# A change to a kernel

A Trainium2 kernel in Tile. Each change is traced through the code before it is run; then its result is given, and at the end why.

## The inputs

From the reference program:

~~~python
D_MODEL = 1024
BATCH = 1
SEQ = 512
DEPTH = 1
POOL_WINDOWS = (2, 4, 8, 16)
POOL_GROUPS = len(POOL_WINDOWS)
POOL_GROUP_W = 128
POOL_W = POOL_GROUPS * POOL_GROUP_W
N_HEADS = 8
HEAD_DIM = 64
N_KV_GROUPS = 2
HEADS_PER_GROUP = N_HEADS // N_KV_GROUPS
ATTN_W = N_HEADS * HEAD_DIM
KV_W = N_KV_GROUPS * HEAD_DIM
N_KV_SLOTS = 6
N_NSA_BRANCHES = 3
CMP_BLOCK = 32
CMP_STRIDE = 16
CMP_HIDDEN = 128
SEL_BLOCK = 64
N_SELECT = 16
WINDOW = 512
QUERY_CHUNK = 16
ROPE_THETA = 500000.0
ROT_DIM = HEAD_DIM // 4
N_MERGE = 2
D_FF = 2816
CONV_WIDTH = 3
IN_W = POOL_W + ATTN_W + N_KV_SLOTS * KV_W + N_HEADS * N_NSA_BRANCHES + N_MERGE * D_MODEL
RMS_EPS = 1e-6
NEG_INF = -1e30
SEL_FORCE = 1e9
kernel_name = "hybrid_pool_nsa_convffn"
_drawn_inputs = setup_inputs
def setup_inputs(seed: int = 0) -> dict:
    key = jax.random.key(seed)
    ks = jax.random.split(key, 20)
    f32 = jnp.float32
    def nrm(k, shape, s):
        return jax.random.normal(k, shape, f32) * s
    x = jax.random.normal(ks[0], (BATCH, SEQ, D_MODEL), f32)
    offsets = jax.random.randint(ks[1], (BATCH, 1), 0, 4096, dtype=jnp.int32)
    positions = (jnp.arange(SEQ, dtype=jnp.int32)[None, :] + offsets).astype(jnp.int32)
    return {
        "x": x,
        "positions": positions,
        "mix_norm_g": 1.0 + nrm(ks[2], (DEPTH, D_MODEL), 0.05),
        "w_in": nrm(ks[3], (DEPTH, D_MODEL, IN_W), D_MODEL ** -0.5),
        "q_norm_g": 1.0 + nrm(ks[4], (DEPTH, HEAD_DIM), 0.05),
        "k_norm_g": 1.0 + nrm(ks[5], (DEPTH, 3, HEAD_DIM), 0.05),
        "cmp_pe": nrm(ks[6], (DEPTH, 2, CMP_BLOCK, HEAD_DIM), 0.1),
        "cmp_w1": nrm(ks[7], (DEPTH, 2, CMP_BLOCK, HEAD_DIM, CMP_HIDDEN), (CMP_BLOCK * HEAD_DIM) ** -0.5),
        "cmp_w2": nrm(ks[8], (DEPTH, 2, CMP_HIDDEN, HEAD_DIM), CMP_HIDDEN ** -0.5),
        "pool_w": nrm(ks[9], (DEPTH, POOL_GROUPS, POOL_GROUP_W, POOL_GROUP_W), POOL_GROUP_W ** -0.5),
        "pool_scale": 1.0 + nrm(ks[10], (DEPTH, POOL_W), 0.1),
        "w_pool_out": nrm(ks[11], (DEPTH, POOL_W, D_MODEL), POOL_W ** -0.5),
        "w_nsa_out": nrm(ks[12], (DEPTH, ATTN_W, D_MODEL), ATTN_W ** -0.5),
        "w_out": nrm(ks[13], (DEPTH, D_MODEL, D_MODEL), D_MODEL ** -0.5),
        "ffn_norm_g": 1.0 + nrm(ks[14], (DEPTH, D_MODEL), 0.05),
        "w_up": nrm(ks[15], (DEPTH, D_MODEL, 2 * D_FF), D_MODEL ** -0.5),
        "conv_w": nrm(ks[16], (DEPTH, CONV_WIDTH, D_FF), CONV_WIDTH ** -0.5),
        "conv_b": nrm(ks[17], (DEPTH, D_FF), 0.01),
        "w_down": nrm(ks[18], (DEPTH, D_FF, D_MODEL), D_FF ** -0.5),
    }
def setup_inputs(seed=0):
    import zlib
    import numpy as np
    out = dict(_drawn_inputs(seed))
    spreads = {}
    factors = {'q_norm_g': 8.0, 'k_norm_g': 8.0, 'cmp_pe': 4.043, 'conv_b': 8.0}
    for name, (base, spread) in spreads.items():
        noise = np.random.default_rng([zlib.crc32(name.encode()), seed]).standard_normal(out[name].shape)
        drawn = base * np.exp(spread * noise) if base else spread * noise
        out[name] = jnp.asarray(drawn.astype(out[name].dtype))
    for name, factor in factors.items():
        out[name] = (out[name] * factor).astype(out[name].dtype)
    return out
~~~

## The kernel

This version passes the check below. Parts that the changes do not touch are left out, as marked.

~~~python
import math
from contextlib import ExitStack
import concourse.bass as bass
import concourse.tile as tile
from concourse import mybir
from concourse._compat import with_exitstack
F32 = mybir.dt.float32
F32R = mybir.dt.float32r
I32 = mybir.dt.int32
AF = mybir.ActivationFunctionType
ALU = mybir.AluOpType
AX = mybir.AxisListType.X
P = 128
T = 512
NT = 4
D = 1024
KD = 8
H = 8
DH = 64
NB = 31
FF = 2816
KF = 22
EPS = 1e-6
BIG = 1e30
INV = [1.0, 0.1939227432012558, 0.03760603070259094, 0.007292664609849453,
       0.0014142135623842478, 0.00027424818836152554, 5.3182957344688475e-05,
       1.0313385246263351e-05]
MAGIC = 12582912.0
TWO_PI_1 = 6.28125
TWO_PI_2 = 0.0019350051879882812
TWO_PI_3 = 3.019916e-07
PAR = {}
# ... lines 33 to 37 left out
NPAR = _o
CST = {}
# ... lines 40 to 43 left out
NCST = _o
@with_exitstack
def hybrid_layer(ctx: ExitStack, tc: tile.TileContext, xT, pos, par, cst, poolw, w1, wa, wb, wf,
                 wpo, wno, wout, wup, wdn, out):
    nc = tc.nc
    PE, ACT, DVE, POOL, SP = nc.tensor, nc.scalar, nc.vector, nc.gpsimd, nc.sync
    const = ctx.enter_context(tc.tile_pool(name="const", bufs=1))
    wpool = ctx.enter_context(tc.tile_pool(name="wpool", bufs=2))
    pages = ctx.enter_context(tc.tile_pool(name="pages", bufs=71))
    psmm = ctx.enter_context(tc.tile_pool(name="psmm", bufs=2, space=bass.MemoryType.PSUM,
                                          reuse_waits="tile"))
    ctx.enter_context(tc.manual_schedule())
    def page(name, shape=(P, T), dt=F32):
        return pages.tile(list(shape), dt, name=name, tag="pg")
    def f32(ap):
        return ap.bitcast(F32)
    chunks, place, loaded = [], {}, {}
    state = {"dma": 0, "split": 0}
    RAW = 3
    def add_chunk(key, ap, width, lo_engine="v"):
        place[key] = len(chunks)
        chunks.append((ap, width, lo_engine))
    def load_to(n):
        while state["dma"] < min(n, len(chunks)):
            i = state["dma"]
            ap, width, _ = chunks[i]
            raw = wpool.tile([P, 1120], F32, name="wraw", bufs=RAW)
            SP.dma_start(raw[:, :width], ap)
            loaded[i] = [raw]
            state["dma"] += 1
    def split_to(n):
        while state["split"] < min(n, len(chunks)):
            i = state["split"]
            load_to(i + 1)
            _, width, lo_engine = chunks[i]
            raw = loaded[i][0]
            hi = wpool.tile([P, 1120], F32R, name="whi")
            lo = wpool.tile([P, 1120], F32R, name="wlo")
            ACT.activation(hi[:, :width], raw[:, :width], AF.Copy)
            eng = DVE if lo_engine == "v" else POOL
            eng.tensor_sub(lo[:, :width], raw[:, :width], f32(hi[:, :width]))
            loaded[i] = [None, hi, lo]
            state["split"] += 1
    def weights(key):
        i = place[key]
        split_to(i + 2)
        load_to(i + 2 + RAW)
        return loaded[i][1], loaded[i][2]
    for k in range(KD):
        add_chunk(("a", k), wa[k], 768)
    for c in range(2):
        add_chunk(("b", c), wb[c].rearrange("p k n -> p (k n)"), 1120)
    NAMES = ["kc", "vc"] + [("u", i) for i in range(4)]
    for i, n in enumerate(NAMES):
        add_chunk(n, wf[i].rearrange("p k n -> p (k n)"), 1024)
    for f in range(8):
        add_chunk(("gp", f), wf[6 + f].rearrange("p k n -> p (k n)"), 1024, "p")
        if f % 2 == 0:
            add_chunk(("po", f // 2), wpo[f // 2].rearrange("p a k n -> p (a k n)"), 1024, "p")
    for f in range(8):
        add_chunk(("gn", f), wf[14 + f].rearrange("p k n -> p (k n)"), 1024, "p")
    for f in range(4):
        add_chunk(("no", f), wno[f].rearrange("p a k n -> p (a k n)"), 1024)
    for f in range(8):
        add_chunk(("out", f), wout[f].rearrange("p k n -> p (k n)"), 1024)
    for f in range(KF):
        add_chunk(("upg", f), wup[f, 0].rearrange("p k n -> p (k n)"), 1024)
        add_chunk(("upv", f), wup[f, 1].rearrange("p k n -> p (k n)"), 1024)
    for f in range(8):
        for c, (k0, k1) in enumerate(((0, 8), (8, 16), (16, 22))):
            add_chunk(("dn", f, c), wdn[f, :, k0:k1, :].rearrange("p k n -> p (k n)"), (k1 - k0) * P)
    def mm3_steps(ps, wh, wl, xh, xl, k0, k1, koff=0, nk=None):
        nk = k1 if nk is None else nk
        for k in range(k0, k1):
            a, b = wh[:, (k - koff) * P:(k - koff + 1) * P], wl[:, (k - koff) * P:(k - koff + 1) * P]
            PE.matmul(ps, a, xh[k], start=(k == 0), stop=False)
            PE.matmul(ps, a, xl[k], start=False, stop=False)
            PE.matmul(ps, b, xh[k], start=False, stop=(k == nk - 1))
            yield 3
    def mm3(*a, **kw):
        for _ in mm3_steps(*a, **kw):
            pass
    fill_queue, credit = [], [0.0]
    def fill(n):
        credit[0] += n
        while credit[0] > 0 and fill_queue:
            try:
                credit[0] -= next(fill_queue[0])
            except StopIteration:
                fill_queue.pop(0)
        if not fill_queue:
            credit[0] = 0.0
    def rsqrt(dst, v, tmp):
        s = [v.shape[0]] + list(v.shape[1:])
        y, a = dst, tmp
        DVE.tensor_copy(a, v.bitcast(I32))
        DVE.tensor_scalar(y.bitcast(I32), a, -0.5, 1597463007.0, op0=ALU.mult, op1=ALU.add)
        for _ in range(3):
            DVE.scalar_tensor_tensor(a, y, -0.5, y, op0=ALU.mult, op1=ALU.mult)
            DVE.tensor_mul(a, a, v)
            DVE.scalar_tensor_tensor(y, a, 1.5, y, op0=ALU.add, op1=ALU.mult)
    cs = const.tile([P, NCST], F32, name="cs")
    pr = const.tile([P, NPAR], F32, name="pr")
    ps_i = const.tile([P, 5], I32, name="ps_i")
    ACT.dma_start(pr, par)
    ACT.dma_start(cs, cst)
    ACT.dma_start(ps_i, pos)
    def C(n):
        return cs[:, CST[n][0]:CST[n][1]]
    def R(n):
        return pr[:, PAR[n][0]:PAR[n][1]]
    ident = C("ident")
    mask = C("mask").rearrange("p (a b) -> p a b", a=NT)
    cmask = C("cmask").rearrange("p (a b) -> p a b", a=NT)
    recip = C("recip").rearrange("p (a b) -> p a b", a=NT)
    ng = R("ng").rearrange("p (a b) -> p a b", a=4)
    convw = R("convw").rearrange("p (a b) -> p a b", a=KF)
    pe = R("pe").rearrange("p (a b) -> p a b", a=2)
    w2 = R("w2").rearrange("p (a b) -> p a b", a=2)
    ones = const.tile([P, P], F32, name="ones")
    POOL.memset(ones, 1.0)
    xr, xh, xl = [None] * KD, [None] * KD, [None] * KD
    acc = page("acc")
    def load_x(k):
        xr[k] = page("xr")
        SP.dma_start(xr[k], xT[k])
    load_x(0)
    load_to(1)
    load_x(1)
    load_to(2)
    lp = ctx.enter_context(tc.tile_pool(name="lp", bufs=1))
    early = ctx.enter_context(ExitStack())
    ep = early.enter_context(tc.tile_pool(name="early", bufs=1))
    pse = ctx.enter_context(ExitStack())
    psa = pse.enter_context(tc.tile_pool(name="psa", bufs=1, space=bass.MemoryType.PSUM,
                                         reuse_waits="tile"))
    psq = [psa.tile([P, 512], F32, name=f"psq{t}") for t in range(NT)]
    psk = [psa.tile([P, 2, 256], F32, name=f"psk{t}") for t in range(2)]
    posf = ep.tile([P, 5], F32, name="posf")
    DVE.tensor_copy(posf, ps_i)
    ang = ep.tile([P, 8, 5, 8], F32, name="ang")
    A, KQ, KH, KL = (ang[:, i] for i in range(4))
    inv = C("inv")
    DVE.tensor_mul(A, posf[:, :, None].to_broadcast([P, 5, 8]), inv[:, None, :].to_broadcast([P, 5, 8]))
    DVE.tensor_scalar(KQ, A, 1.0 / (2.0 * math.pi), MAGIC, op0=ALU.mult, op1=ALU.add)
    DVE.tensor_scalar_add(KQ, KQ, -MAGIC)
    DVE.tensor_scalar(KH, KQ, MAGIC * 4096.0, -MAGIC * 4096.0, op0=ALU.add, op1=ALU.add)
    DVE.tensor_sub(KL, KQ, KH)
    for c in (TWO_PI_1, TWO_PI_2, TWO_PI_3):
        for kk in (KH, KL):
            DVE.scalar_tensor_tensor(A, kk, -c, A, op0=ALU.mult, op1=ALU.add)
    lim = 3.1415925
    DVE.tensor_scalar(A, A, lim, -lim, op0=ALU.min, op1=ALU.max)
    rope = const.tile([P, 2, 5, 2, 8], F32, name="rope")
    ACT.activation(rope[:, 1, :, 1], A, AF.Sin)
    DVE.scalar_tensor_tensor(KQ, A, -1.0, A, op0=ALU.mult, op1=ALU.max)
    DVE.tensor_scalar(KQ, KQ, -1.0, math.pi / 2, op0=ALU.mult, op1=ALU.add)
    ACT.activation(rope[:, 0, :, 0], KQ, AF.Sin)
    DVE.tensor_copy(rope[:, 0, :, 1], rope[:, 0, :, 0])
    DVE.tensor_scalar_mul(rope[:, 1, :, 0], rope[:, 1, :, 1], -1.0)
    gq = ep.tile([P, DH], F32, name="gq")
    DVE.tensor_scalar_mul(gq, ng[:, 0], -0.125)
    mixg = R("mixg")
    for k in range(KD):
        if k >= 1 and k + 1 < KD:
            load_x(k + 1)
        xh[k] = page("xh", dt=F32R)
        xl[k] = page("xl", dt=F32R)
        ACT.activation(xh[k], xr[k], AF.Copy, scale=mixg[:, k:k + 1])
        DVE.scalar_tensor_tensor(xl[k], xr[k], mixg[:, k:k + 1], f32(xh[k]), op0=ALU.mult,
                                 op1=ALU.subtract)
        split_to(k + 1)
        load_to(k + 3)
        if k == 0:
            ACT.activation(acc, xr[k], AF.Square)
        else:
            sq = page("sq")
            ACT.activation(sq, xr[k], AF.Square)
            POOL.tensor_add(acc, acc, sq)
        _, wh, wl = loaded[place["a", k]]
        for a, b, s, e in ((xh, wh, k == 0, False), (xl, wh, False, False), (xh, wl, False, k == KD - 1)):
            for t in range(NT):
                st = a[k][:, t * P:(t + 1) * P]
                PE.matmul(psq[t], st, b[:, 0:512], start=s, stop=e)
                PE.matmul(psk[t // 2][:, t % 2], st, b[:, 512:768], start=s and t % 2 == 0, stop=e,
                          skip_group_check=True)
    weights(("b", 0))
    small = ep.tile([P, 6, 48], F32, name="small")
    rstd = const.tile([P, NT], F32, name="rstd")
    def norm_rstd(acc_tile, dst, pool):
        pt = pool.tile([P, 512], F32, name="mm")
        for t in range(NT):
            PE.matmul(pt[:, t:t + 1], acc_tile[:, t * P:(t + 1) * P], ones[:, 0:1], start=True, stop=True)
        v = const.tile([P, 2, NT], F32, name="nrv")
        DVE.tensor_scalar(v[:, 0], pt[:, 0:NT], 1.0 / D, EPS, op0=ALU.mult, op1=ALU.add)
        rsqrt(dst, v[:, 0], v[:, 1])
    def bcast_rstd(col, dst, pool):
        dg = page("diag", (P, NT, P))
        for t in range(NT):
            DVE.tensor_scalar_mul(dg[:, t], ident, col[:, t:t + 1])
        pt = pool.tile([P, 512], F32, name="mm")
        for t in range(NT):
            PE.matmul(pt[:, t * P:(t + 1) * P], ones, dg[:, t], start=True, stop=True)
        ACT.activation(dst, pt, AF.Copy)
    norm_rstd(acc, rstd, psmm)
    rhalf = const.tile([P, NT], F32, name="rhalf")
    DVE.tensor_scalar_mul(rhalf, rstd, 0.5)
    rb = const.tile([P, T], F32, name="rb")
    qk, ss = [None] * NT, small[:, 0].rearrange("p (t h) -> p t h", t=NT)
    def qk_out(t):
        x = ep.tile([P, 12, DH], F32, name=f"qk{t}")
        qk[t] = x
        xf = x.rearrange("p h d -> p (h d)")
        ACT.activation(xf[:, 0:512], psq[t], AF.Copy, scale=rstd[:, t:t + 1])
        ACT.activation(xf[:, 512:768], psk[t // 2][:, t % 2], AF.Copy, scale=rstd[:, t:t + 1])
        s = ep.tile([P, 12, DH], F32, name="sqk")
        ACT.activation(s, x, AF.Square)
        DVE.tensor_reduce(ss[:, t], s, axis=AX, op=ALU.add)
    vv, gates = [None] * NT, const.tile([P, NT, 24], F32, name="gates")
    pb = {}
    def proj_b(t):
        pt = psmm.tile([P, 512], F32, name="mm")
        pb[t] = pt
        for k in range(KD):
            wh, wl = (w[:, (k % 4) * 280:(k % 4 + 1) * 280] for w in loaded[place["b", k // 4]][1:])
            tk = slice(t * P, (t + 1) * P)
            PE.matmul(pt[:, :280], xh[k][:, tk], wh, start=(k == 0), stop=False)
            PE.matmul(pt[:, :280], xh[k][:, tk], wl, start=False, stop=False)
            PE.matmul(pt[:, :280], xl[k][:, tk], wh, start=False, stop=(k == KD - 1))
    def proj_b_out(t):
        pt = pb[t]
        v = page("vv", (P, 4, 2, DH), F32R)
        pv = pt[:, 0:256].rearrange("p (a d) -> p a d", a=4)
        ACT.activation(v[:, :, 0], pv, AF.Copy, scale=rstd[:, t:t + 1])
        DVE.scalar_tensor_tensor(v[:, :, 1], pv, rstd[:, t:t + 1], f32(v[:, :, 0]), op0=ALU.mult,
                                 op1=ALU.subtract)
        ACT.activation(gates[:, t], pt[:, 256:280], AF.Tanh, scale=rhalf[:, t:t + 1])
        vv[t] = v
    def rope_on(x, tmp, idx, n):
        np_ = x.shape[0]
        ct = rope[:np_, 0, idx].rearrange("p a b -> p (a b)")
        for o, i in ((0, 1), (1, 0)):
            DVE.tensor_mul(tmp[:, :, o * 8:(o + 1) * 8], x[:, :, i * 8:(i + 1) * 8],
                           rope[:np_, 1, idx, o][:, None, :].to_broadcast([np_, n, 8]))
        DVE.tensor_mul(x[:, :, 0:16], x[:, :, 0:16], ct[:, None, :].to_broadcast([np_, n, 16]))
        DVE.tensor_add(x[:, :, 0:16], x[:, :, 0:16], tmp)
    var, rs, tmp48 = small[:, 1], small[:, 2], small[:, 3]
    rs_t = rs.rearrange("p (t h) -> p t h", t=NT)
    QT = {}
    KT = {}
    split_q = {}
    def qk_norm(t):
        x = qk[t]
        DVE.tensor_mul(x, x, rs_t[:, t][:, :, None].to_broadcast([P, 12, DH]))
        POOL.tensor_mul(x[:, 8:12].rearrange("p (b g) d -> p b g d", b=2),
                        x[:, 8:12].rearrange("p (b g) d -> p b g d", b=2),
                        ng[:, 2:4][:, :, None, :].to_broadcast([P, 2, 2, DH]))
        DVE.tensor_mul(x[:, 0:8], x[:, 0:8], gq[:, None, :].to_broadcast([P, 8, DH]))
        tmp = ep.tile([P, 12, 16], F32, name="rt", bufs=2)
        rope_on(x, tmp, t, 12)
        qs = [page("qs", (P, 4, 2, DH), F32R) for _ in range(2)]
        ks = [page("ks", (P, 4, 2, DH), F32R) for _ in range(2)]
        for g in range(2):
            xg = x[:, 4 * g:4 * g + 4]
            ACT.activation(qs[g][:, :, 0], xg, AF.Copy)
            DVE.tensor_sub(qs[g][:, :, 1], xg, f32(qs[g][:, :, 0]))
        kx = x[:, 8:12][:, :, None, :].to_broadcast([P, 4, 2, DH])
        ACT.activation(ks[0], kx, AF.Copy)
        DVE.tensor_sub(ks[1], kx, f32(ks[0]))
        split_q[t] = (qs, ks)
    def qk_transpose(t):
        qs, ks = split_q[t]
        for g in range(2):
            pt = psl.tile([P, 4, P], F32, name="tr")
            for i in range(4):
                PE.transpose(pt[:, i], f32(qs[g][:, i].rearrange("p a d -> p (a d)")), ident)
            QT[g, t] = page("qt", (P, 4, P), F32R)
            ACT.activation(QT[g, t], pt, AF.Copy)
        for s in range(2):
            pt = psl.tile([P, 2, 2, P], F32, name="tr")
            for g in range(2):
                for b in range(2):
                    PE.transpose(pt[:, g, b], f32(ks[s][:, 2 * b + g].rearrange("p a d -> p (a d)")), ident)
            KT[s, t] = page("kt", (P, 2, 2, P), F32R)
            ACT.activation(KT[s, t], pt, AF.Copy)
    w1t = []
    for i in range(2):
        w = [page("w1") for _ in range(4)]
        for j in range(4):
            SP.dma_start(w[j].rearrange("p (a b) -> p a b", a=4), w1[i, :, 4 * j:4 * j + 4])
        w1t.append(w)
    pw = page("pw", (P, 4, P))
    SP.dma_start(pw, poolw)
    def feature_tile(key):
        wh, wl = weights(key)
        pt = psmm.tile([P, 512], F32, name="mm")
        yield from mm3_steps(pt, wh, wl, xh, xl, 0, KD)
        return pt
    KC = {}
    def cmp_in(i, key):
        pt = yield from feature_tile(key)
        kc = page("kc", (P, 2, 256))
        for g in range(2):
            for par_ in range(2):
                DVE.tensor_mul(kc[par_ * 64:(par_ + 1) * 64, g],
                               pt[g * 64:(g + 1) * 64, par_::2], rb[g * 64:(g + 1) * 64, par_::2])
        KC[i] = kc
    UB = [page("ypl%d" % i, dt=F32R) for i in range(8)]
# ... lines 352 to 354 left out
    def pool_in(gi):
        w = 2 << gi
        pt = yield from feature_tile(("u", gi))
        u = page("u")
        DVE.tensor_mul(u, pt, rb)
        src = u
        for lvl in range(gi + 1):
            sh = 1 << lvl
            dst = page("ps")
            POOL.tensor_copy(dst[:, 0:sh], src[:, 0:sh])
            POOL.tensor_add(dst[:, sh:], src[:, sh:], src[:, :T - sh])
            src = dst
        m = page("pm")
        DVE.scalar_tensor_tensor(m[:, w:], src[:, w:], 1.0 / w, u[:, w:], op0=ALU.mult, op1=ALU.subtract)
        DVE.tensor_mul(m[:, 0:w], src[:, 0:w], recip[:, gi, 0:w])
        DVE.tensor_sub(m[:, 0:w], m[:, 0:w], u[:, 0:w])
        hi, lo = page("pmh", dt=F32R), page("pml", dt=F32R)
        ACT.activation(hi, m, AF.Copy)
        DVE.tensor_sub(lo, m, f32(hi))
        pooled[gi] = (hi, lo)
    pscale = R("pscale")
    def pool_mix(gi):
        if gi == 0:
            ACT.activation(pwh, pw, AF.Copy)
            DVE.tensor_sub(pwl, pw, f32(pwh))
        hi, lo = pooled[gi]
        pt = psmm.tile([P, 512], F32, name="mm")
        PE.matmul(pt, pwh[:, gi], hi, start=True, stop=False)
        PE.matmul(pt, pwh[:, gi], lo, start=False, stop=False)
        PE.matmul(pt, pwl[:, gi], hi, start=False, stop=True)
        ACT.activation(yph[gi], pt, AF.Copy, scale=pscale[:, gi:gi + 1])
        DVE.scalar_tensor_tensor(ypl[gi], pt, pscale[:, gi:gi + 1], f32(yph[gi]), op0=ALU.mult,
                                 op1=ALU.subtract)
        yield 3
    gpy, thn = [None] * 8, [None] * 8
    def gate_tile(key):
        pt = yield from feature_tile(key)
        t = page("th")
        DVE.tensor_mul(t, pt, rb)
        ACT.activation(t, t, AF.Tanh, scale=0.5)
        return t
    def pool_gate(f):
        gpy[f] = yield from gate_tile(("gp", f))
    def pool_out(f):
        wh, wl = weights(("po", f // 2))
        o = (f % 2) * 512
        pt = psmm.tile([P, 512], F32, name="mm")
        yield from mm3_steps(pt, wh[:, o:o + 512], wl[:, o:o + 512], yph, ypl, 0, 4)
        DVE.scalar_tensor_tensor(gpy[f], gpy[f], 1.0, pt, op0=ALU.add, op1=ALU.mult)
    def nsa_gate(f):
        thn[f] = yield from gate_tile(("gn", f))
    proj_b(0)
    bcast_rstd(rstd, rb, psmm)
    qk_out(0)
    qk_out(1)
    proj_b_out(0)
    proj_b(1)
    qk_out(2)
    qk_out(3)
    pse.close()
    psl = ctx.enter_context(ExitStack())
    late_ps = psl
    psl = late_ps.enter_context(tc.tile_pool(name="psl", bufs=2, space=bass.MemoryType.PSUM,
                                             reuse_waits="tile"))
    DVE.tensor_scalar(var, small[:, 0], 1.0 / DH, EPS, op0=ALU.mult, op1=ALU.add)
    rsqrt(rs, var, tmp48)
    proj_b_out(1)
    qk_norm(0)
    proj_b(2)
    proj_b_out(2)
    proj_b(3)
    proj_b_out(3)
    DVE.tensor_scalar(gates, gates, 1.0, 0.5, op0=ALU.add, op1=ALU.mult)
    kcT = lp.tile([P, 2, 64], F32R, name="kcT")
    vst = lp.tile([96, 2, DH], F32R, name="vst")
    chid, kcs = {}, []
    def compress(i):
        pt = psl.tile([P, 512], F32, name="tr")
        for l in range(16):
            PE.matmul(pt[:, 128:129], w1t[i][l // 4][:, (l % 4) * P:(l % 4 + 1) * P], pe[:, i, l:l + 1],
                      start=(l == 0), stop=(l == 15))
        for l in range(16):
            PE.matmul(pt[:, 0:62], w1t[i][l // 4][:, (l % 4) * P:(l % 4 + 1) * P],
                      KC[i][:, :, l:l + 8 * (NB - 1) + 1:8],
                      start=(l == 0), stop=(l == 15))
        b = lp.tile([P, 2], F32, name="cb", bufs=2)
        DVE.tensor_copy(b[:, 0:1], pt[:, 128:129])
        DVE.tensor_scalar_mul(b[:, 1:2], pt[:, 128:129], 0.5)
        ph = pt[:, 0:62].rearrange("p (g n) -> p g n", g=2)
        hid = lp.tile([P, 2, 32], F32, name="hid", bufs=2)
        th = lp.tile([P, 2, NB], F32, name="hth", bufs=2)
        z = lp.tile([P, 2, NB], F32, name="hz", bufs=2)
        DVE.memset(hid, 0.0)
        ACT.activation(th, ph, AF.Tanh, bias=b[:, 1:2], scale=0.5)
        DVE.tensor_scalar_add(z, ph, b[:, 0:1])
        DVE.scalar_tensor_tensor(hid[:, :, 0:NB], th, 1.0, z, op0=ALU.add, op1=ALU.mult)
        chid[i] = hid
    def compress_out(i):
        pk = psl.tile([P, 512], F32, name="tr")
        PE.matmul(pk[0:64, 0:64], chid[i].rearrange("p g n -> p (g n)"), w2[:, i], start=True, stop=True)
        return pk
    def compress_k():
        pk = compress_out(0)
        x = lp.tile([64, 1, DH], F32, name="kcx")
        DVE.tensor_scalar_mul(x[:, 0], pk[0:64, 0:64], 0.5)
        sq = lp.tile([64, DH], F32, name="kcs")
        sm = lp.tile([64, 4], F32, name="kcm")
        DVE.tensor_mul(sq, x[:, 0], x[:, 0])
        DVE.tensor_reduce(sm[:, 0:1], sq, axis=AX, op=ALU.add)
        DVE.tensor_scalar(sm[:, 1:2], sm[:, 0:1], 1.0 / DH, EPS, op0=ALU.mult, op1=ALU.add)
        rsqrt(sm[:, 2:3], sm[:, 1:2], sm[:, 3:4])
        DVE.scalar_tensor_tensor(x[:, 0], x[:, 0], sm[:, 2:3], ng[0:64, 1], op0=ALU.mult, op1=ALU.mult)
        tmp = lp.tile([64, 1, 16], F32, name="kct")
        rope_on(x, tmp, 4, 1)
        ks = lp.tile([64, 2, 2, DH], F32R, name="kcsp")
        kx = x.to_broadcast([64, 2, DH])
        ACT.activation(ks[:, 0], kx, AF.Copy)
        DVE.tensor_sub(ks[:, 1], kx, f32(ks[:, 0]))
        kcs.append(ks)
    def compress_kt():
        ks = kcs[0]
        pt = psl.tile([P, 512], F32, name="tr")
        for s in range(2):
            PE.transpose(pt[:, s * 64:(s + 1) * 64], f32(ks[:, s].rearrange("p a d -> p (a d)")),
                         ident[0:64, 0:64])
        ACT.activation(kcT, pt[:, 0:128].rearrange("p (a b) -> p a b", a=2), AF.Copy)
    def compress_v():
        pk = compress_out(1)
        for g in range(2):
            src = pk[g * 32:(g + 1) * 32, 0:64]
            for s in range(2):
                ACT.activation(vst[s * 32:(s + 1) * 32, g], src, AF.Copy, scale=0.5)
            DVE.scalar_tensor_tensor(vst[64:96, g], src, 0.5, f32(vst[g * 32:(g + 1) * 32, g]),
                                     op0=ALU.mult, op1=ALU.subtract)
# ... lines 489 to 491 left out
    def cmp_scores(i):
        pt = psl.tile([P, 8, 32], F32, name="tr", padded_shape=[P, 16, 32])
        for h in range(H):
            g, hh = divmod(h, 4)
            for s in range(2):
                PE.matmul(pt[:, h], QT[g, i][:, hh], kcT[:, s, g * 32:(g + 1) * 32], start=(s == 0),
                          stop=(s == 1))
        e = page("ce", (P, 8, 32))
        sm = lp.tile([P, 3, 8], F32, name="csm", bufs=2)
        DVE.tensor_add(e, pt, cmask[:, i][:, None, :].to_broadcast([P, 8, 32]))
        DVE.tensor_reduce(sm[:, 0], e, axis=AX, op=ALU.min)
        DVE.tensor_sub(e, e, sm[:, 0][:, :, None].to_broadcast([P, 8, 32]))
        ACT.activation(e, e, AF.Exp, scale=-1.0)
        DVE.tensor_reduce(sm[:, 1], e, axis=AX, op=ALU.add)
        DVE.reciprocal(sm[:, 2], sm[:, 1])
        DVE.scalar_tensor_tensor(sm[:, 2], sm[:, 2], valid[:, i:i + 1], gates[:, i, 0::3],
                                 op0=ALU.mult, op1=ALU.mult)
        DVE.tensor_mul(e, e, sm[:, 2][:, :, None].to_broadcast([P, 8, 32]))
        st = late.tile([P, 8, 3, 32], F32R, name="cst")
        ACT.activation(st[:, :, 0], e, AF.Copy)
        ACT.activation(st[:, :, 2], e, AF.Copy)
        DVE.tensor_sub(st[:, :, 1], e, f32(st[:, :, 0]))
        cps[i] = st
    def cmp_transpose(i):
        for g in range(2):
            pt = psl.tile([P, 4, P], F32, name="tr")
            for hh in range(4):
                PE.transpose(pt[0:96, hh], f32(cps[i][:, 4 * g + hh].rearrange("p a n -> p (a n)")), ident)
            ACT.activation(PTc[g][:, :, i * P:(i + 1) * P], pt[0:96], AF.Copy)
# ... lines 521 to 523 left out
    def scores(h, i):
        g, hh = divmod(h, 4)
        n = i + 1
        ps = psl.tile([P, 4, 2, P], F32, name="sc", bufs=1)
        for j in range(n):
            for s in range(2):
                PE.matmul(ps[:, j], QT[g, i][:, hh], KT[s, j][:, g], start=(s == 0 and j % 2 == 0),
                          stop=(s == 1), skip_group_check=True)
        sm = lp.tile([P, 4, 2], F32, name="asm", bufs=4)
        if n > 2:
            pp = [page("pp")[:, :n * P].rearrange("p (j k) -> p j k", k=P) for _ in range(2)]
        else:
            x = page("pp").rearrange("p (b j k) -> p b j k", b=2, k=P)
            pp = [x[:, b, :n] for b in range(2)]
        for b in range(2):
            DVE.tensor_tensor_reduce(out=pp[b], in0=ps[:, 0:n, b], in1=mask[:, NT - n:NT], scale=1.0,
                                     scalar=3.0e38, op0=ALU.add, op1=ALU.min, accum_out=sm[:, 0, b:b + 1])
        for b in range(2):
            ACT.activation(pp[b], pp[b], AF.Exp, bias=sm[:, 0, b:b + 1], scale=-1.0,
                           accum_out=sm[:, 1, b:b + 1])
        DVE.reciprocal(sm[:, 2], sm[:, 1])
        DVE.tensor_mul(sm[:, 3], sm[:, 2], gates[:, i, 3 * h + 1:3 * h + 3])
        for b in range(2):
            DVE.tensor_scalar_mul(pp[b], pp[b], sm[:, 3, b:b + 1])
            Pt[h, b, i] = pp[b]
    BLOCKS = (((0, 0), (0, 1), (0, 2), (0, 3)), ((1, 1), (1, 2), (1, 3)),
              (None, (3, 3), (2, 2), (2, 3)))
    def transposes(h, b, r):
# ... lines 552 to 555 left out
        pt = psl.tile([P, 512], F32, name="tr")
# ... lines 557 to 561 left out
        DVE.tensor_sub(lo[:, s], pt[:, s], f32(hi[:, s]))
        a = PT.setdefault((h, b), ([None] * 3, [None] * 3))
        a[0][r], a[1][r] = hi, lo
    def av(h, b):
        g = h // 4
        hi, lo = PT[h, b]
        if b == 0:
            po[h] = psl.tile([P, 512], F32, name="av", bufs=2)
        o = po[h]
        parts = [(0, 0, 0, 0), (1, 0, 1, 128), (2, 256, 2, 256), (2, 0, 3, 256)]
        if b == 1:
            PE.matmul(o[0:64], vst[:, g], PTc[g][:, h % 4], start=False, stop=False)
            parts = parts[::-1]
        for r, s, j, t0 in parts:
            n = 512 - t0
            v = vv[j][:, 2 * b + g]
            def low():
                PE.matmul(o[0:64, t0:], v[:, 0], lo[r][:, s:s + n], start=False, stop=False)
            if b == 1:
                low()
            PE.matmul(o[:, t0:], v.rearrange("p a d -> p (a d)"), hi[r][:, s:s + n],
                      start=(b == 0 and j == 0), stop=(b == 1 and j == 0))
            if b == 0:
                low()
    def av_out(h):
        o = po[h]
        c = h % 2
        tmp = page("ot")
        if c == 0:
            Oraw[h // 2] = page("oraw")
        x = Oraw[h // 2]
        ACT.activation(tmp[0:64], o[64:128], AF.Copy)
        DVE.tensor_add(x[c * 64:(c + 1) * 64], o[0:64], tmp[0:64])
        if c == 1:
            ACT.activation(Oh[h // 2], x, AF.Copy)
            DVE.tensor_sub(Ol[h // 2], x, f32(Oh[h // 2]))
    fill_queue += [cmp_in(0, "kc"), cmp_in(1, "vc")] + [pool_in(gi) for gi in range(4)]
    fill_queue += [pool_mix(gi) for gi in range(4)]
    for f in range(8):
        fill_queue += [pool_gate(f), pool_out(f)]
    fill_queue += [nsa_gate(f) for f in range(8)]
    fill(24)
    qk_transpose(0)
    qk_norm(1)
    fill(24.5)
    qk_transpose(1)
    compress(0)
    qk_norm(2)
    fill(12)
    compress(1)
    compress_k()
    fill(12)
    qk_transpose(2)
    compress_v()
    qk_norm(3)
    early.close()
    late_sb = ctx.enter_context(ExitStack())
    late = late_sb.enter_context(tc.tile_pool(name="late", bufs=1, reuse_waits="tile"))
    PTc += [late.tile([96, 4, T], F32R, name=f"ptc{g}") for g in range(2)]
    fill(12)
    compress_kt()
    fill(12)
    qk_transpose(3)
    cmp_scores(0)
    scores(0, 0)
    fill(9)
    cmp_scores(1)
    scores(0, 1)
    fill(9)
    cmp_transpose(0)
    cmp_scores(2)
    scores(0, 2)
    fill(9)
    cmp_transpose(1)
    cmp_scores(3)
    scores(0, 3)
    fill(9)
    cmp_transpose(2)
    fill(6)
    cmp_transpose(3)
    fill(3)
    GAP = 5.2
    for h in range(H):
        def nxt(i):
            if h + 1 < H:
                scores(h + 1, i)
        for step in (lambda: nxt(3), lambda: transposes(h, 0, 0), lambda: transposes(h, 0, 1), lambda: nxt(2),
                     lambda: transposes(h, 0, 2), lambda: transposes(h, 1, 0), lambda: nxt(1),
                     lambda: av(h, 0), lambda: transposes(h, 1, 1), lambda: transposes(h, 1, 2),
                     lambda: nxt(0), lambda: av(h, 1), lambda: av_out(h)):
            step()
            fill(GAP)
    while fill_queue:
        fill(24)
    late_sb.close()
    late_ps.close()
    psz = ctx.enter_context(tc.tile_pool(name="psz", bufs=6, space=bass.MemoryType.PSUM,
                                         reuse_waits="tile"))
    turn = [0]
    def bank():
        turn[0] += 1
        pool = psmm if turn[0] % 4 == 0 else psz
        return pool.tile([P, 512], F32, name="mm")
    mh, ml = [], []
    for f in range(8):
        wh, wl = weights(("no", f // 2))
        o = (f % 2) * 512
        pt = bank()
        mm3(pt, wh[:, o:o + 512], wl[:, o:o + 512], Oh, Ol, 0, 4)
        m = thn[f]
        DVE.scalar_tensor_tensor(m, m, 1.0, pt, op0=ALU.add, op1=ALU.mult)
        DVE.tensor_add(m, m, gpy[f])
        hi, lo = page("mh", dt=F32R), page("ml", dt=F32R)
        ACT.activation(hi, m, AF.Copy, scale=0.5)
        DVE.scalar_tensor_tensor(lo, m, 0.5, f32(hi), op0=ALU.mult, op1=ALU.subtract)
        mh.append(hi)
        ml.append(lo)
    x2, gh, gl = [], [], []
    acc = page("acc")
    ffng = R("ffng")
    for f in range(8):
        xres = page("xres")
        SP.dma_start(xres, xT[f])
        wh, wl = weights(("out", f))
        pt = bank()
# ... lines 687 to 691 left out
        ACT.activation(hi, x, AF.Copy, scale=ffng[:, f:f + 1])
# ... lines 693 to 701 left out
    rstd2 = const.tile([P, NT], F32, name="rstd2")
    rb2 = const.tile([P, T], F32, name="rb2")
    convb = R("convb")
    yh, yl = [], []
    def up_pair(f, after=(None, None)):
        pts = []
        for s, key in enumerate(("upg", "upv")):
# ... lines 709 to 714 left out
        pg, pv = pts
        g, t = page("fg"), page("ft")
        DVE.tensor_mul(g, pg, rb2)
        ACT.activation(t, g, AF.Identity, scale=convw[:, f, 2:3], bias=convb[:, f:f + 1])
# ... lines 719 to 737 left out
        pt = bank()
# ... lines 739 to 744 left out
_INS = ["xT", "pos", "par", "cst", "poolw", "w1", "wa", "wb", "wf", "wpo", "wno", "wout", "wup", "wdn"]
def _layout(x, positions, mix_norm_g, w_in, q_norm_g, k_norm_g, cmp_pe, cmp_w1, cmp_w2, pool_w,
# ... lines 747 to 750 left out
    A = {}
# ... lines 752 to 758 left out
    def cols(a, n):
        return f(a)[0].reshape(n, P).T
    def stack2(a):
        return a.reshape(16, 2, DH, -1).transpose(1, 2, 0, 3).reshape(P, 16, -1)
# ... lines 763 to 773 left out
    q, kk = np.arange(P)[:, None], np.arange(P)[None, :]
# ... lines 775 to 782 left out
    cst = {
        "ident": np.eye(P), "mask": mask.reshape(P, -1), "cmask": cmask.reshape(P, -1),
        "valid": (t >= 31).astype(np.float32), "recip": np.broadcast_to(recip.reshape(-1), (P, 64)),
        "inv": np.broadcast_to(np.array(INV, np.float32), (P, 8)),
    }
# ... lines 788 to 795 left out
    def tiles(w):
        k, m = w.shape
        return w.reshape(k // P, P, m // P, P).transpose(2, 1, 0, 3)
    A["wf"] = np.concatenate([tiles(kv[:, 0]), tiles(kv[:, 1]), tiles(w_in[:, :512]),
                              tiles(w_in[:, 1816:])])
# ... lines 801 to 806 left out
def kernel(**inputs):
# ... lines 808 to 814 left out
    args = [nc.dram_tensor(n, a.shape, _mybir.dt.from_np(a.dtype), kind="ExternalInput").ap()
            for n, a in arrays.items()]
    args.append(nc.dram_tensor("out", (KD, P, T), F32, kind="ExternalOutput").ap())
# ... lines 818 to 823 left out
~~~

## The check

Each version is built for the chip and then run in the instruction-level simulator with its race detector on. The run must end, and the outputs must be finite and agree with the reference within bounds. A version can fail by a data race, a semaphore race, a deadlock, NaN or inf, wrong values, a read of memory that it has not written, or a refusal by the build. The simulator fills memory that was never written with NaN and refuses most reads of bytes that still belong to an earlier tile. Tile gives a tile its slot at its first write; tiles of one tag take their slots in the order in which the code first writes them, while other ready work may be reordered; a deadlock over slots is found when the kernel is built.

## Change 1, to the kernel above

~~~diff
--- before.py
+++ after.py
@@ -95,7 +95,7 @@
         add_chunk(("b", c), wb[c].rearrange("p k n -> p (k n)"), 1120)
     NAMES = ["kc", "vc"] + [("u", i) for i in range(4)]
     for i, n in enumerate(NAMES):
-        add_chunk(n, wf[i].rearrange("p k n -> p (k n)"), 1024)
+        add_chunk(n, wf[i].rearrange("p k n -> p (k n)"), 1024, "p")
     for f in range(8):
         add_chunk(("gp", f), wf[6 + f].rearrange("p k n -> p (k n)"), 1024, "p")
         if f % 2 == 0:
@@ -170,7 +170,6 @@
     load_x(0)
     load_to(1)
     load_x(1)
-    load_to(2)
     lp = ctx.enter_context(tc.tile_pool(name="lp", bufs=1))
     early = ctx.enter_context(ExitStack())
     ep = early.enter_context(tc.tile_pool(name="early", bufs=1))
@@ -179,55 +178,31 @@
                                          reuse_waits="tile"))
     psq = [psa.tile([P, 512], F32, name=f"psq{t}") for t in range(NT)]
     psk = [psa.tile([P, 2, 256], F32, name=f"psk{t}") for t in range(2)]
-    posf = ep.tile([P, 5], F32, name="posf")
-    DVE.tensor_copy(posf, ps_i)
-    ang = ep.tile([P, 8, 5, 8], F32, name="ang")
-    A, KQ, KH, KL = (ang[:, i] for i in range(4))
-    inv = C("inv")
-    DVE.tensor_mul(A, posf[:, :, None].to_broadcast([P, 5, 8]), inv[:, None, :].to_broadcast([P, 5, 8]))
-    DVE.tensor_scalar(KQ, A, 1.0 / (2.0 * math.pi), MAGIC, op0=ALU.mult, op1=ALU.add)
-    DVE.tensor_scalar_add(KQ, KQ, -MAGIC)
-    DVE.tensor_scalar(KH, KQ, MAGIC * 4096.0, -MAGIC * 4096.0, op0=ALU.add, op1=ALU.add)
-    DVE.tensor_sub(KL, KQ, KH)
-    for c in (TWO_PI_1, TWO_PI_2, TWO_PI_3):
-        for kk in (KH, KL):
-            DVE.scalar_tensor_tensor(A, kk, -c, A, op0=ALU.mult, op1=ALU.add)
-    lim = 3.1415925
-    DVE.tensor_scalar(A, A, lim, -lim, op0=ALU.min, op1=ALU.max)
     rope = const.tile([P, 2, 5, 2, 8], F32, name="rope")
-    ACT.activation(rope[:, 1, :, 1], A, AF.Sin)
-    DVE.scalar_tensor_tensor(KQ, A, -1.0, A, op0=ALU.mult, op1=ALU.max)
-    DVE.tensor_scalar(KQ, KQ, -1.0, math.pi / 2, op0=ALU.mult, op1=ALU.add)
-    ACT.activation(rope[:, 0, :, 0], KQ, AF.Sin)
-    DVE.tensor_copy(rope[:, 0, :, 1], rope[:, 0, :, 0])
-    DVE.tensor_scalar_mul(rope[:, 1, :, 0], rope[:, 1, :, 1], -1.0)
-    gq = ep.tile([P, DH], F32, name="gq")
-    DVE.tensor_scalar_mul(gq, ng[:, 0], -0.125)
-    mixg = R("mixg")
-    for k in range(KD):
-        if k >= 1 and k + 1 < KD:
-            load_x(k + 1)
-        xh[k] = page("xh", dt=F32R)
-        xl[k] = page("xl", dt=F32R)
-        ACT.activation(xh[k], xr[k], AF.Copy, scale=mixg[:, k:k + 1])
-        DVE.scalar_tensor_tensor(xl[k], xr[k], mixg[:, k:k + 1], f32(xh[k]), op0=ALU.mult,
-                                 op1=ALU.subtract)
-        split_to(k + 1)
-        load_to(k + 3)
-        if k == 0:
-            ACT.activation(acc, xr[k], AF.Square)
-        else:
-            sq = page("sq")
-            ACT.activation(sq, xr[k], AF.Square)
-            POOL.tensor_add(acc, acc, sq)
-        _, wh, wl = loaded[place["a", k]]
-        for a, b, s, e in ((xh, wh, k == 0, False), (xl, wh, False, False), (xh, wl, False, k == KD - 1)):
-            for t in range(NT):
-                st = a[k][:, t * P:(t + 1) * P]
-                PE.matmul(psq[t], st, b[:, 0:512], start=s, stop=e)
-                PE.matmul(psk[t // 2][:, t % 2], st, b[:, 512:768], start=s and t % 2 == 0, stop=e,
-                          skip_group_check=True)
-    weights(("b", 0))
+    gq = const.tile([P, DH], F32, name="gq")
+    def rope_tables():
+        posf = ep.tile([P, 5], F32, name="posf")
+        ang = ep.tile([P, 4, 5, 8], F32, name="ang")
+        A, KQ, KH, KL = (ang[:, i] for i in range(4))
+        inv = C("inv")
+        DVE.tensor_copy(posf, ps_i)
+        DVE.tensor_mul(A, posf[:, :, None].to_broadcast([P, 5, 8]), inv[:, None, :].to_broadcast([P, 5, 8]))
+        DVE.tensor_scalar(KQ, A, 1.0 / (2.0 * math.pi), MAGIC, op0=ALU.mult, op1=ALU.add)
+        DVE.tensor_scalar_add(KQ, KQ, -MAGIC)
+        DVE.tensor_scalar(KH, KQ, MAGIC * 4096.0, -MAGIC * 4096.0, op0=ALU.add, op1=ALU.add)
+        DVE.tensor_sub(KL, KQ, KH)
+        for c in (TWO_PI_1, TWO_PI_2, TWO_PI_3):
+            for kk in (KH, KL):
+                DVE.scalar_tensor_tensor(A, kk, -c, A, op0=ALU.mult, op1=ALU.add)
+        lim = 3.1415925
+        DVE.tensor_scalar(A, A, lim, -lim, op0=ALU.min, op1=ALU.max)
+        ACT.activation(rope[:, 1, :, 1], A, AF.Sin)
+        DVE.scalar_tensor_tensor(KQ, A, -1.0, A, op0=ALU.mult, op1=ALU.max)
+        DVE.tensor_scalar(KQ, KQ, -1.0, math.pi / 2, op0=ALU.mult, op1=ALU.add)
+        ACT.activation(rope[:, 0, :, 0], KQ, AF.Sin)
+        DVE.tensor_copy(rope[:, 0, :, 1], rope[:, 0, :, 0])
+        DVE.tensor_scalar_mul(rope[:, 1, :, 0], rope[:, 1, :, 1], -1.0)
+        DVE.tensor_scalar_mul(gq, ng[:, 0], -0.125)
     small = ep.tile([P, 6, 48], F32, name="small")
     rstd = const.tile([P, NT], F32, name="rstd")
     def norm_rstd(acc_tile, dst, pool):
@@ -245,40 +220,96 @@
         for t in range(NT):
             PE.matmul(pt[:, t * P:(t + 1) * P], ones, dg[:, t], start=True, stop=True)
         ACT.activation(dst, pt, AF.Copy)
-    norm_rstd(acc, rstd, psmm)
     rhalf = const.tile([P, NT], F32, name="rhalf")
-    DVE.tensor_scalar_mul(rhalf, rstd, 0.5)
     rb = const.tile([P, T], F32, name="rb")
+    mixg = R("mixg")
+    def split_x(k):
+        xh[k] = page("xh", dt=F32R)
+        xl[k] = page("xl", dt=F32R)
+        ACT.activation(xh[k], xr[k], AF.Copy, scale=mixg[:, k:k + 1])
+        DVE.scalar_tensor_tensor(xl[k], xr[k], mixg[:, k:k + 1], f32(xh[k]), op0=ALU.mult,
+                                 op1=ALU.subtract)
+    def square_x(k):
+        if k == 0:
+            ACT.activation(acc, xr[k], AF.Square)
+        else:
+            sq = page("sq")
+            ACT.activation(sq, xr[k], AF.Square)
+            POOL.tensor_add(acc, acc, sq)
+    def round_a(k):
+        _, wh, wl = loaded[place["a", k]]
+        for a, b, s, e in ((xh, wh, k == 0, False), (xl, wh, False, False), (xh, wl, False, k == KD - 1)):
+            for t in range(NT):
+                st = a[k][:, t * P:(t + 1) * P]
+                PE.matmul(psq[t], st, b[:, 0:512], start=s, stop=e)
+                PE.matmul(psk[t // 2][:, t % 2], st, b[:, 512:768], start=s and t % 2 == 0, stop=e,
+                          skip_group_check=True)
+    split_x(0)
+    split_to(1)
+    load_x(2)
+    load_to(2)
+    split_x(1)
+    for k in range(KD):
+        round_a(k)
+        split_to(k + 2)
+        for n in (2 * k + 2, 2 * k + 3):
+            if n < KD:
+                split_x(n)
+                if n + 1 < KD:
+                    load_x(n + 1)
+        load_to(k + 4)
+        for n in (2 * k, 2 * k + 1):
+            if n < KD:
+                square_x(n)
+        if k == 3:
+            rope_tables()
+        if k == 4:
+            norm_rstd(acc, rstd, psmm)
+            DVE.tensor_scalar_mul(rhalf, rstd, 0.5)
+        if k == 5:
+            bcast_rstd(rstd, rb, psmm)
+    split_to(place["b", 1] + 1)
+    load_to(place["b", 1] + 1 + RAW)
     qk, ss = [None] * NT, small[:, 0].rearrange("p (t h) -> p t h", t=NT)
-    def qk_out(t):
-        x = ep.tile([P, 12, DH], F32, name=f"qk{t}")
-        qk[t] = x
-        xf = x.rearrange("p h d -> p (h d)")
-        ACT.activation(xf[:, 0:512], psq[t], AF.Copy, scale=rstd[:, t:t + 1])
-        ACT.activation(xf[:, 512:768], psk[t // 2][:, t % 2], AF.Copy, scale=rstd[:, t:t + 1])
+    def qk_square(t):
         s = ep.tile([P, 12, DH], F32, name="sqk")
-        ACT.activation(s, x, AF.Square)
+        ACT.activation(s[:, 0:8].rearrange("p h d -> p (h d)"), psq[t], AF.Square, scale=rstd[:, t:t + 1])
+        ACT.activation(s[:, 8:12].rearrange("p h d -> p (h d)"), psk[t // 2][:, t % 2], AF.Square,
+                       scale=rstd[:, t:t + 1])
         DVE.tensor_reduce(ss[:, t], s, axis=AX, op=ALU.add)
     vv, gates = [None] * NT, const.tile([P, NT, 24], F32, name="gates")
     pb = {}
-    def proj_b(t):
+    def b_weights(k):
+        return (w[:, (k % 4) * 280:(k % 4 + 1) * 280] for w in loaded[place["b", k // 4]][1:])
+    def proj_v(r):
         pt = psmm.tile([P, 512], F32, name="mm")
-        pb[t] = pt
-        for k in range(KD):
-            wh, wl = (w[:, (k % 4) * 280:(k % 4 + 1) * 280] for w in loaded[place["b", k // 4]][1:])
-            tk = slice(t * P, (t + 1) * P)
-            PE.matmul(pt[:, :280], xh[k][:, tk], wh, start=(k == 0), stop=False)
-            PE.matmul(pt[:, :280], xh[k][:, tk], wl, start=False, stop=False)
-            PE.matmul(pt[:, :280], xl[k][:, tk], wh, start=False, stop=(k == KD - 1))
-    def proj_b_out(t):
-        pt = pb[t]
+        pb[r] = pt
+        for t in (2 * r, 2 * r + 1):
+            o, tk = pt[:, (t % 2) * 256:(t % 2 + 1) * 256], slice(t * P, (t + 1) * P)
+            for k in range(KD):
+                wh, wl = b_weights(k)
+                PE.matmul(o, xh[k][:, tk], wh[:, 0:256], start=(k == 0), stop=False)
+                PE.matmul(o, xh[k][:, tk], wl[:, 0:256], start=False, stop=False)
+                PE.matmul(o, xl[k][:, tk], wh[:, 0:256], start=False, stop=(k == KD - 1))
+    def v_out(t):
+        pv = pb[t // 2][:, (t % 2) * 256:(t % 2 + 1) * 256].rearrange("p (a d) -> p a d", a=4)
         v = page("vv", (P, 4, 2, DH), F32R)
-        pv = pt[:, 0:256].rearrange("p (a d) -> p a d", a=4)
         ACT.activation(v[:, :, 0], pv, AF.Copy, scale=rstd[:, t:t + 1])
         DVE.scalar_tensor_tensor(v[:, :, 1], pv, rstd[:, t:t + 1], f32(v[:, :, 0]), op0=ALU.mult,
                                  op1=ALU.subtract)
-        ACT.activation(gates[:, t], pt[:, 256:280], AF.Tanh, scale=rhalf[:, t:t + 1])
         vv[t] = v
+    def proj_gates():
+        pt = psmm.tile([P, 512], F32, name="mm")
+        for t in range(NT):
+            o, tk = pt[:, t * 24:(t + 1) * 24], slice(t * P, (t + 1) * P)
+            for k in range(KD):
+                wh, wl = b_weights(k)
+                PE.matmul(o, xh[k][:, tk], wh[:, 256:280], start=(k == 0), stop=False)
+                PE.matmul(o, xh[k][:, tk], wl[:, 256:280], start=False, stop=False)
+                PE.matmul(o, xl[k][:, tk], wh[:, 256:280], start=False, stop=(k == KD - 1))
+        for t in range(NT):
+            ACT.activation(gates[:, t], pt[:, t * 24:(t + 1) * 24], AF.Tanh, scale=rhalf[:, t:t + 1])
+        DVE.tensor_scalar(gates, gates, 1.0, 0.5, op0=ALU.add, op1=ALU.mult)
     def rope_on(x, tmp, idx, n):
         np_ = x.shape[0]
         ct = rope[:np_, 0, idx].rearrange("p a b -> p (a b)")
@@ -292,13 +323,19 @@
     QT = {}
     KT = {}
     split_q = {}
-    def qk_norm(t):
-        x = qk[t]
-        DVE.tensor_mul(x, x, rs_t[:, t][:, :, None].to_broadcast([P, 12, DH]))
+    def qk_scale(t):
+        x = ep.tile([P, 12, DH], F32, name=f"qk{t}")
+        qk[t] = x
+        DVE.tensor_mul(x[:, 0:8], psq[t].rearrange("p (h d) -> p h d", d=DH),
+                       rs_t[:, t, 0:8][:, :, None].to_broadcast([P, 8, DH]))
+        DVE.tensor_mul(x[:, 8:12], psk[t // 2][:, t % 2].rearrange("p (h d) -> p h d", d=DH),
+                       rs_t[:, t, 8:12][:, :, None].to_broadcast([P, 4, DH]))
+        POOL.tensor_mul(x[:, 0:8], x[:, 0:8], gq[:, None, :].to_broadcast([P, 8, DH]))
         POOL.tensor_mul(x[:, 8:12].rearrange("p (b g) d -> p b g d", b=2),
                         x[:, 8:12].rearrange("p (b g) d -> p b g d", b=2),
                         ng[:, 2:4][:, :, None, :].to_broadcast([P, 2, 2, DH]))
-        DVE.tensor_mul(x[:, 0:8], x[:, 0:8], gq[:, None, :].to_broadcast([P, 8, DH]))
+    def qk_rope(t):
+        x = qk[t]
         tmp = ep.tile([P, 12, 16], F32, name="rt", bufs=2)
         rope_on(x, tmp, t, 12)
         qs = [page("qs", (P, 4, 2, DH), F32R) for _ in range(2)]
@@ -319,6 +356,7 @@
                 PE.transpose(pt[:, i], f32(qs[g][:, i].rearrange("p a d -> p (a d)")), ident)
             QT[g, t] = page("qt", (P, 4, P), F32R)
             ACT.activation(QT[g, t], pt, AF.Copy)
+            fill(3)
         for s in range(2):
             pt = psl.tile([P, 2, 2, P], F32, name="tr")
             for g in range(2):
@@ -326,6 +364,7 @@
                     PE.transpose(pt[:, g, b], f32(ks[s][:, 2 * b + g].rearrange("p a d -> p (a d)")), ident)
             KT[s, t] = page("kt", (P, 2, 2, P), F32R)
             ACT.activation(KT[s, t], pt, AF.Copy)
+            fill(3)
     w1t = []
     for i in range(2):
         w = [page("w1") for _ in range(4)]
@@ -403,28 +442,29 @@
         DVE.scalar_tensor_tensor(gpy[f], gpy[f], 1.0, pt, op0=ALU.add, op1=ALU.mult)
     def nsa_gate(f):
         thn[f] = yield from gate_tile(("gn", f))
-    proj_b(0)
-    bcast_rstd(rstd, rb, psmm)
-    qk_out(0)
-    qk_out(1)
-    proj_b_out(0)
-    proj_b(1)
-    qk_out(2)
-    qk_out(3)
+    proj_v(0)
+    qk_square(0)
+    qk_square(1)
+    qk_square(2)
+    qk_square(3)
+    DVE.tensor_scalar(var, small[:, 0], 1.0 / DH, EPS, op0=ALU.mult, op1=ALU.add)
+    rsqrt(rs, var, tmp48)
+    DVE.tensor_mul(rs_t, rs_t, rstd[:, :, None].to_broadcast([P, NT, 12]))
+    v_out(0)
+    v_out(1)
+    qk_scale(0)
+    qk_scale(1)
+    proj_v(1)
+    qk_rope(0)
+    v_out(2)
+    v_out(3)
+    proj_gates()
+    qk_scale(2)
+    qk_scale(3)
     pse.close()
-    psl = ctx.enter_context(ExitStack())
-    late_ps = psl
+    late_ps = ctx.enter_context(ExitStack())
     psl = late_ps.enter_context(tc.tile_pool(name="psl", bufs=2, space=bass.MemoryType.PSUM,
                                              reuse_waits="tile"))
-    DVE.tensor_scalar(var, small[:, 0], 1.0 / DH, EPS, op0=ALU.mult, op1=ALU.add)
-    rsqrt(rs, var, tmp48)
-    proj_b_out(1)
-    qk_norm(0)
-    proj_b(2)
-    proj_b_out(2)
-    proj_b(3)
-    proj_b_out(3)
-    DVE.tensor_scalar(gates, gates, 1.0, 0.5, op0=ALU.add, op1=ALU.mult)
     kcT = lp.tile([P, 2, 64], F32R, name="kcT")
     vst = lp.tile([96, 2, DH], F32R, name="vst")
     chid, kcs = {}, []
@@ -600,46 +640,35 @@
     for f in range(8):
         fill_queue += [pool_gate(f), pool_out(f)]
     fill_queue += [nsa_gate(f) for f in range(8)]
-    fill(24)
+    fill(18)
     qk_transpose(0)
-    qk_norm(1)
-    fill(24.5)
+    qk_rope(1)
+    fill(12)
     qk_transpose(1)
     compress(0)
-    qk_norm(2)
-    fill(12)
+    qk_rope(2)
+    fill(9)
     compress(1)
     compress_k()
-    fill(12)
+    fill(6)
     qk_transpose(2)
     compress_v()
-    qk_norm(3)
+    qk_rope(3)
     early.close()
     late_sb = ctx.enter_context(ExitStack())
     late = late_sb.enter_context(tc.tile_pool(name="late", bufs=1, reuse_waits="tile"))
     PTc += [late.tile([96, 4, T], F32R, name=f"ptc{g}") for g in range(2)]
-    fill(12)
+    fill(9)
     compress_kt()
-    fill(12)
+    fill(9)
     qk_transpose(3)
-    cmp_scores(0)
-    scores(0, 0)
-    fill(9)
-    cmp_scores(1)
-    scores(0, 1)
-    fill(9)
-    cmp_transpose(0)
-    cmp_scores(2)
-    scores(0, 2)
-    fill(9)
-    cmp_transpose(1)
-    cmp_scores(3)
-    scores(0, 3)
-    fill(9)
-    cmp_transpose(2)
-    fill(6)
-    cmp_transpose(3)
-    fill(3)
+    for i in range(NT):
+        cmp_scores(i)
+        fill(3)
+        scores(0, i)
+        fill(9)
+        cmp_transpose(i)
+        fill(3)
     GAP = 5.2
     for h in range(H):
         def nxt(i):
~~~

### Trace

1. Hunks in order.
 - The `NAMES` chunks get `"p"`: `wlo` for kc, vc and u is written by POOL.
 - `load_to(2)` moves later (SP queue, `wraw`).
 - The rope code becomes `rope_tables()`; `ang` shrinks from 8 to 4 planes, and `gq` moves from `ep` to `const`.
 - The x/weight loop is split into `split_x`, `square_x` and `round_a`; `norm_rstd` and `bcast_rstd` move inside (tag `mm`).
 - `qk_out` becomes `qk_square`/`qk_scale`, reading `psq`/`psk` directly.
 - `proj_b` becomes `proj_v` (two 256-column groups per bank) and `proj_gates` (four 24-column groups).
 - `qk_norm` becomes `qk_scale` and `qk_rope`; `qk_transpose` gains four `fill(3)`.
 - `pse.close()` comes later; fill amounts change; the `cmp_scores`/`scores`/`cmp_transpose` order changes.

2. x tiles. Before the loop, `load_x` 0, 1, 2 and `split_x` 0, 1 run. k=0: `split_x(2)`, `load_x(3)`, `split_x(3)`, `load_x(4)`. k=1: splits 4, 5, loads 5, 6. k=2: splits 6, 7, loads 7. Each x is loaded before its split, and `round_a(k)` always finds `xh[k]`. `square_x` takes pairs 0-1, 2-3, 4-5, 6-7 at k=0..3, so `acc` holds all eight squares before `norm_rstd` at k=4.

3. Weight chunks. a0..a7 are 0..7; b0, b1 are 8, 9. Before round 0, `split_to(1)` makes chunk 0. After `round_a(k)`, `split_to(k + 2)` makes chunk k+1, taking the `whi`/`wlo` slots of chunk k-1, already consumed. At k=3 that is chunk 4 in chunk 2's slot; at k=7 it is b0 in a6's slot. `split_to(place["b", 1] + 1)` is 10 and puts b1 in a7's slot. Raw: `load_to(k + 4)` loads through k+3, reusing the raw slot of chunk k, whose split is emitted. The last `load_to(13)` reuses raw 7, 8, 9, all split. Could b0 or b1 be overwritten before `proj_gates`? The next `weights` call is inside the first `fill(18)`, after `proj_gates`.

4. PSUM space. `psq` takes four banks, `psk` two, `psmm` two: eight. `psl` opens after `pse.close()`, and the last `psq`/`psk` readers, `qk_scale(2)` and `qk_scale(3)`, are emitted before it. `psl` then needs tr 2, sc 2, av 2: six. The closure name `psl` is bound before the first `qk_transpose`, and `late_ps` is still closed later.

5. Accumulation bits. Do two groups in one bank destroy each other in `proj_v`? The Trainium skill's PSUM page says `first_mm` clears bits, not data, over the bank. Here t is the outer loop: group t has all 24 matmuls before group t+1 starts, so the clear hits a finished sum. `proj_gates` has the same nesting. For `psk`, `start=s and t % 2 == 0` starts only the even half; the odd half finds clear bits at k=0 and overwrites.

6. Rotation of `mm`: norm (slot 0), bcast (1), `proj_v(0)` (0, after the DVE read of norm), `proj_v(1)` (1, after the `rb` copy), `proj_gates` (0, after `v_out(0)` and `v_out(1)`), the kc tile (1, after `v_out(2)` and `v_out(3)`). Every evacuation precedes the reuse in code. ACT and DVE both read a `proj_v` bank, but its accesses are to one tensor and Tile orders same-bank pairs.

7. Values. `qk_square` gives (rstd·q)², ACT applying scale before the function; `var` is the mean plus EPS, `rsqrt(rs, ...)` follows, then `rs_t` is multiplied by `rstd`. `qk_scale` multiplies raw q by that product, equal to the old two-stage scaling. The gains commute. All four `qk_square` calls fill `ss` before `var` reads it. `rstd` was written at k=4 and `rhalf` immediately after, before `proj_gates`.

8. Operand rules. `qk_scale` on DVE has one PSUM input and one SBUF input. The POOL multiplies touch only `x`, `gq` and `ng`, all SBUF. The POOL `tensor_sub` for kc, vc, u reads raw and hi and writes lo, all SBUF, as gp chunks do. The 24-column matmul output fits one bank.

9. First readers. `gq` and `rope` are written at k=3; `gq` is read in `qk_scale`, `rope` in `qk_rope` and `compress_k`. `posf`, `ang` and `inv` are now local; no printed line reads them outside. `rb` is written at k=5, read first in `cmp_in`. `early.close()` follows `qk_rope(3)`, the last user of `qk[3]`; `qk_transpose(3)` reads only `split_q` pages.

10. Is `KC[0]` set before `compress(0)`, now that fills are smaller? A tile is 8 yields of 3. `fill(18)` gives 6; in `qk_transpose(0)` the first two fills give 7 and 8, the third hits the tail and sets `KC[0]`, then starts vc; the fourth gives vc step 2. `fill(12)` gives step 6. `qk_transpose(1)` gives 7, 8, then the tail sets `KC[1]`. Both precede their `compress`.

11. The `cst` tag has one slot in `late`. Now each `cmp_scores(i)` is followed by `cmp_transpose(i)` before `cmp_scores(i+1)`, so each release is already in code when the slot is next needed. `scores(0, i)` reads KT j ≤ i, all made.

12. Pages. Fills before the head loop total 171 against 141.5. At the start there are 32 (acc, xr, xh, xl, sq) + diag 1 + w1 8 + pw 1 = 42 of 71. In the head loop `gpy` and `thn` come about 0.44 head earlier, raising demand by roughly one page at a given head, while `xh`/`xl` (16 pages) also free earlier. Lines 352-354 and parts of `transposes` are left out, so the exact peak cannot be formed; no printed line shows a cycle.

13. SBUF bytes, padded to 32. pages 71·2048 = 145408; wpool 7·4480 = 31360; const as printed, widths inferred from the views, 11552 including `gq` 256; lp 4576: 192896. New `ep`: qk 12288, sqk 3072, rt 1536, small 1152, posf 32, ang 640 = 18720. `late`: 16384 + 3072 = 19456, the larger. Peak 212352 against about 208 KiB. The old peak was 192640 + 19616 = 212256, so growth is 96 bytes, leaving about 500. The skill gives the usable size only as about 208 KiB, but the sum fits.

14. Weighing. No fault was found. The riskiest new access is the direct read of `psq`/`psk` in `qk_scale` just before their banks pass to `psl`; `pse.close()` after `qk_scale(3)` closes it, as Tile's release waits cover those readers. Residual risk is page pressure from earlier fills and the thin SBUF margin. The forecast is a pass.

Verdict before the run: it passes the check (chance of passing: 77 in 100).

### Result

The version passed the check.

## Why change 1 passed

A near version deadlocked:

~~~text
DeadlockException: Deadlock detected!
Tile wraw_1648 (needed by I-1649, InstDMACopy from kernel.py::71) is waiting for a slot of tag 'wraw' (without tag= or offset=, a tile's tag is its name) of pool 'wpool' (bufs=3); all of that tag's slots are held by wraw_1139, wraw_1233, wraw_1401.
Tile cst_1522 (needed by I-1523, InstActivation from kernel.py::551) is waiting for a slot of tag 'cst' (without tag= or offset=, a tile's tag is its name) of pool 'late' (bufs=1); all of that tag's slots are held by cst_1452.
If the tiles on a line above must be live at the same time, raise bufs= for their tag or give some of them another tag.
  line 858, in kernel: with _tile.TileContext(nc) as tc:
~~~

From that version to this one:

~~~diff
--- before.py
+++ after.py
@@ -663,22 +663,11 @@
     fill(9)
     qk_transpose(3)
-    cmp_scores(0)
-    scores(0, 0)
-    fill(9)
-    cmp_scores(1)
-    scores(0, 1)
-    fill(9)
-    cmp_transpose(0)
-    cmp_scores(2)
-    scores(0, 2)
-    fill(9)
-    cmp_transpose(1)
-    cmp_scores(3)
-    scores(0, 3)
-    fill(9)
-    cmp_transpose(2)
-    fill(6)
-    cmp_transpose(3)
-    fill(3)
+    for i in range(NT):
+        cmp_scores(i)
+        fill(3)
+        scores(0, i)
+        fill(9)
+        cmp_transpose(i)
+        fill(3)
     GAP = 5.2
     for h in range(H):
~~~

The place most easily broken is the one `cst` slot: `late` has `bufs=1`. The ACT queue stalls at `ACT.activation(st[:, :, 0], e, AF.Copy)` until `cmp_transpose` of the previous tile has read that slot on PE. The new loop puts `cmp_transpose(i)` before `cmp_scores(i+1)`, so those transposes never sit behind work that needs the stalled ACT.

The near version keeps `cmp_scores(3)`, `scores(0, 3)`, `fill(9)`, then `cmp_transpose(2)`. Its fills reach 111 units, 37 steps, before `cmp_scores(0)`. The four `fill(9)` calls reach steps 40, 43, 46 and 49. Step 49 is `pool_mix(0)`, after six feature tiles of 8 steps; its matmul needs `pwh`, written by ACT behind the stalled `cst` write. PE then never reaches `cmp_transpose(2)`.

The message names `cst_1522` held by `cst_1452`, likely tiles 3 and 2; the `wraw` wait is likely a consequence, since `split_to` runs its `hi` copy on the same ACT queue. The message does not name `pool_mix`.

The old kernel has the same order, but its fills reach only step 45 before `cmp_transpose(2)`, still inside `pool_in(3)`. The deciding rule, one slot plus in-order queues, comes from the code and message; the Trainium skill's PSUM page states FIFO for ScalarE.

On a chip. No chip run of this version is shown, and a pass in the simulator leaves that open.

The trace in hindsight. The forecast was right. Step 11 decided it: each `cmp_transpose(i)` is in code before the next `cst` is needed. It did not count the fill phase that makes the old order fatal. Step 3 is false in "The last `load_to(13)` reuses raw 7, 8, 9": `load_to(11)` at k=7 already puts chunk 10 in raw 7's slot, so the last call loads 11 and 12 into 8 and 9 only; those are split, so the conclusion stands. Steps 12 and 13 rested on left-out lines for the page peak and constant widths; the pass settles both doubts for the build and simulator.

To carry over. When a change shifts how much interleaved filler is emitted, check every single-slot tile whose next write is queued before its last read: count the filler steps between them and see whether any needs the engine that the write stalls.
